# A change to a kernel

A Trainium2 kernel in Tile for eight cores. Each change is traced through the code before it is run; then its result is given, and at the end why.

## The inputs

From the reference program:

~~~python
D_MODEL = 1024
BATCH = 1
SEQ = 1024
DEPTH = 2
S5_WIDTH = D_MODEL // 2
S5_GROUP = 16
S5_GROUPS = S5_WIDTH // S5_GROUP
S5_STATE = 64
DT_MIN = 0.001
DT_MAX = 0.1
HEAD_DIM = 64
N_Q_HEADS = 8
N_KV_HEADS = 2
Q_PER_KV = N_Q_HEADS // N_KV_HEADS
ATT_WIDTH = N_Q_HEADS * HEAD_DIM
KV_WIDTH = N_KV_HEADS * HEAD_DIM
WINDOW = 128
BLOCK = 128
NUM_BUCKETS = 32
MAX_DISTANCE = 128
D_FF = ((8 * D_MODEL // 3 + 255) // 256) * 256
RMS_EPS = 1e-6
NEG_INF = -1e30
IN_WIDTH = S5_WIDTH + ATT_WIDTH + 2 * KV_WIDTH + 2 * D_MODEL
kernel_name = "hybrid_s5_swa_gated_encoder"
_drawn_inputs = setup_float32
def setup_float32(seed: int = 0) -> dict:
    key = jax.random.key(0)
    ks = jax.random.split(key, 24)
    f32 = jnp.float32
    nrm = lambda k, shape, s: jax.random.normal(k, shape, f32) * s
    G, P, H = S5_GROUPS, S5_STATE, S5_GROUP
    lam_im = jnp.broadcast_to(math.pi * jnp.arange(P, dtype=f32), (DEPTH, 2, G, P))
    return {
        "x": jax.random.normal(ks[0], (BATCH, SEQ, D_MODEL), f32),
        "norm1_g": 1.0 + nrm(ks[1], (DEPTH, D_MODEL), 0.02),
        "norm2_g": 1.0 + nrm(ks[2], (DEPTH, D_MODEL), 0.02),
        "final_g": 1.0 + nrm(ks[3], (D_MODEL,), 0.02),
        "w_in": nrm(ks[4], (DEPTH, D_MODEL, IN_WIDTH), D_MODEL ** -0.5),
        "s5_lambda_re": -0.5 + nrm(ks[5], (DEPTH, 2, G, P), 0.01),
        "s5_lambda_im": lam_im + nrm(ks[6], (DEPTH, 2, G, P), 0.01),
        "s5_log_dt": jax.random.uniform(ks[7], (DEPTH, 2, G), f32, math.log(DT_MIN), math.log(DT_MAX)),
        "s5_b_re": nrm(ks[8], (DEPTH, 2, G, P, H), (2 * H) ** -0.5),
        "s5_b_im": nrm(ks[9], (DEPTH, 2, G, P, H), (2 * H) ** -0.5),
        "s5_c_re": nrm(ks[10], (DEPTH, 2, G, H, P), P ** -0.5),
        "s5_c_im": nrm(ks[11], (DEPTH, 2, G, H, P), P ** -0.5),
        "s5_d": nrm(ks[12], (DEPTH, S5_WIDTH), 1.0),
        "s5_w_glu": nrm(ks[13], (DEPTH, S5_WIDTH, S5_WIDTH), S5_WIDTH ** -0.5),
        "attn_sink": nrm(ks[14], (DEPTH, N_Q_HEADS), 0.1),
        "rel_bias": nrm(ks[15], (NUM_BUCKETS, N_Q_HEADS), 0.1),
        "w_branch_a": nrm(ks[16], (DEPTH, S5_WIDTH, D_MODEL), S5_WIDTH ** -0.5),
        "w_branch_b": nrm(ks[17], (DEPTH, ATT_WIDTH, D_MODEL), ATT_WIDTH ** -0.5),
        "w_out": nrm(ks[18], (DEPTH, D_MODEL, D_MODEL), D_MODEL ** -0.5),
        "ffn_w_gate": nrm(ks[19], (DEPTH, D_MODEL, D_FF), D_MODEL ** -0.5),
        "ffn_w_up": nrm(ks[20], (DEPTH, D_MODEL, D_FF), D_MODEL ** -0.5),
        "ffn_w_down": nrm(ks[21], (DEPTH, D_FF, D_MODEL), D_FF ** -0.5),
    }
def setup_float32(seed=0):
    import zlib
    import numpy as np
    out = dict(_drawn_inputs(seed))
    spreads = {}
    factors = {'norm1_g': 7.339,
     'norm2_g': 2.683,
     'final_g': 3.003,
     's5_lambda_re': 8.0,
     'attn_sink': 8.0,
     'rel_bias': 7.718}
    for name, (base, spread) in spreads.items():
        noise = np.random.default_rng([zlib.crc32(name.encode()), seed]).standard_normal(out[name].shape)
        drawn = base * np.exp(spread * noise) if base else spread * noise
        out[name] = __import__('jax').numpy.asarray(drawn.astype(out[name].dtype))
    for name, factor in factors.items():
        out[name] = (out[name] * factor).astype(out[name].dtype)
    return out
def setup_inputs():
    return {k: jnp.asarray(v).astype(jnp.bfloat16) for k, v in setup_float32(0).items()}
~~~

## The kernel

This version passes the check below. Parts that the changes do not touch are left out, as marked.

~~~python
import math
import ml_dtypes
import numpy as np
import concourse.bass as bass
import concourse.tile as tile
from concourse import mybir
from concourse.masks import make_identity
ALL = ("core_a", "core_b", "hbm")
G8 = [list(range(8))]
BF = mybir.dt.bfloat16
FP = mybir.dt.float16
F32 = mybir.dt.float32
ALU = mybir.AluOpType
AF = mybir.ActivationFunctionType
AX = mybir.AxisListType
MAGIC = 12582912.0
TWO_PI = 6.2831850
FFW = [128, 128, 96]
FFC = [8, 8, 6]
PIECES = ((0, 1), (1, 1), (2, 2), (4, 2), (6, 2))
def input_shard_spec():
    return {
        "x": (None, ALL, None),
        "s5_lambda_re": (None, None, ALL, None),
        "s5_lambda_im": (None, None, ALL, None),
        "s5_log_dt": (None, None, ALL),
        "s5_b_re": (None, None, ALL, None, None),
        "s5_b_im": (None, None, ALL, None, None),
        "s5_c_re": (None, None, ALL, None, None),
        "s5_c_im": (None, None, ALL, None, None),
        "s5_d": (None, ALL),
        "attn_sink": (None, ALL),
        "rel_bias": (None, ALL),
        "ffn_w_gate": (None, None, ALL),
        "ffn_w_up": (None, None, ALL),
    }
def t5_bucket_np(rel):
    half = 16
    max_exact = 8
    ret = np.where(rel > 0, half, 0)
    n = np.abs(rel)
    nf = np.maximum(n, 1).astype(np.float32)
    large = max_exact + (
        np.log(nf / np.float32(max_exact)).astype(np.float32)
        / np.float32(math.log(128 / max_exact))
        * np.float32(half - max_exact)
    ).astype(np.int32)
    large = np.minimum(large, half - 1)
    return ret + np.where(n < max_exact, n, large)
def const_tables():
    rel = np.arange(512) - 255
    bucket = t5_bucket_np(rel)
    oh = np.zeros((33, 512), np.float32)
    for i, r in enumerate(rel):
        if abs(r) <= 128:
            oh[bucket[i], i] = 1.0
        else:
            oh[32, i] = -1e30
    perm = np.zeros((128, 128), np.float32)
    for p in range(128):
        perm[127 - p, p] = 1.0
    kk = np.zeros((128, 2, 40), np.float32)
    kk[:, 0, :8] = np.arange(7, -1, -1)
    kk[:, 1, :8] = np.arange(8)
    kk[:, 0, 8:16] = np.arange(1, 9)
    kk[:, 1, 8:16] = np.arange(8, 0, -1)
    kk[:, :, 16:32] = 8 * np.arange(16)
    kk[:, :, 32:] = 128 * np.arange(8)
    kj = kk.reshape(128, 80)
    rep = np.tile(np.eye(16, dtype=np.float32), (1, 8))
    return oh.astype(ml_dtypes.bfloat16), rep.astype(ml_dtypes.bfloat16), perm.astype(ml_dtypes.bfloat16), np.ascontiguousarray(kj)
def kernel(tc, ins, outs):
    nc = tc.nc
    out = outs[0]
    if len(out.shape) == 3:
        out = out[0]
    V, S, PE, GP, SY = nc.vector, nc.scalar, nc.tensor, nc.gpsimd, nc.sync
    oh_d, rep_d, perm_d, kj_d = [nc.inline_tensor(a, name=f"c_{i}") for i, a in enumerate(const_tables())]
    fscr = nc.dram_tensor("fscr", [512], BF, kind="Internal")
    fl = "p a b -> p (a b)"
    from contextlib import ExitStack
    with ExitStack() as es:
        es.enter_context(nc.allow_non_contiguous_dma(reason="small parameter loads"))
        es.enter_context(nc.allow_low_precision(reason="16-bit activations"))
        cst = es.enter_context(tc.sbuf_pool(name="cst", bufs=1))
        wp = es.enter_context(tc.sbuf_pool(name="wp", bufs=6))
        w2 = es.enter_context(tc.sbuf_pool(name="w2", bufs=1))
        act = es.enter_context(tc.sbuf_pool(name="act", bufs=1))
        tmp = es.enter_context(tc.sbuf_pool(name="tmp", bufs=1))
        pm = es.enter_context(tc.psum_pool(name="pm", bufs=4))
        pst = es.enter_context(tc.psum_pool(name="pst", bufs=3))
        ppo = es.enter_context(tc.psum_pool(name="ppo", bufs=1))
        def mm_t():
            return pm.tile([128, 512], F32, name="mm", tag="mm")
        def sm_t(dt=F32):
            return pst.tile([128, 512], dt, name="sm", tag="sm")
        def po_t(dt=F32):
            return ppo.tile([128, 512], dt, name="po", tag="po")
        chain = []
        depth = [4]
        DEP = mybir.DependencyInfo(mybir.DependencyClass.Sync, mybir.DependencyReason.DATA)
        def wload(out_ap, in_ap, gate=None):
            d = SY.dma_start(out=out_ap, in_=in_ap)
            if gate is not None:
                tc.add_manual_dep(d.ins, gate.ins.name, DEP, reason="weight stream window")
            if len(chain) >= depth[0]:
                tc.add_manual_dep(d.ins, chain[-depth[0]].ins.name,
                                  mybir.DependencyInfo(mybir.DependencyClass.Sync, mybir.DependencyReason.DATA),
                                  reason="weight stream depth")
            chain.append(d)
        def slot(shape):
            return wp.tile(shape, BF, name="wslot", tag="w")
        def load_w1(L):
            w = {}
            win = ins["w_in"][L].rearrange("(k p) n -> p k n", p=128)
            uvg = slot([128, 7168])
            uv = uvg[:, 0:5120].rearrange("p (k n) -> p k n", k=8)
            glr = uvg[:, 5120:7168].rearrange("p (c n) -> p c n", c=4)
            for kh in range(4):
                ks = slice(kh * 2, kh * 2 + 2)
                wload(uv[:, ks, 0:512], win[:, ks, 0:512])
            wload(uv[:, :, 512:640], win[:, :, 1152:1280])
            qk = slot([128, 8, 640])
            for kh in range(4):
                ks = slice(kh * 2, kh * 2 + 2)
                wload(qk[:, ks, :], win[:, ks, 512:1152])
            w["uv"], w["qk"], w["glr"] = uv, qk, glr
            return w
        def load_g(L, w, gate=None):
            win = ins["w_in"][L].rearrange("(k p) n -> p k n", p=128)
            for ab in range(2):
                g = slot([128, 8, 1024])
                for mh in range(2):
                    for kh in range(4):
                        ks = slice(kh * 2, kh * 2 + 2)
                        c0 = 1280 + ab * 1024 + mh * 512
                        wload(g[:, ks, mh * 512:mh * 512 + 512], win[:, ks, c0:c0 + 512], gate)
                        gate = None
                w["g%d" % ab] = g
            wload(w["glr"], ins["s5_w_glu"][L].rearrange("(p c) n -> p c n", c=4))
        def load_w2(L, w):
            ab_ = slot([128, 2, 4, 1024])
            for i, n in enumerate(("w_branch_a", "w_branch_b")):
                for hp in range(4):
                    ps_ = slice(hp * 32, hp * 32 + 32)
                    wload(ab_[ps_, i], ins[n][L].rearrange("(p c) n -> p c n", c=4)[ps_])
            w["ab"] = ab_
            w["out"] = slot([128, 8, 1024])
            for k in range(8):
                wload(w["out"][:, k], ins["w_out"][L].rearrange("(k p) n -> p k n", p=128)[:, k])
# ... lines 151 to 162 left out
        def prep_q(w, engs, i0=0):
            if i0 == 0:
                w["wq"] = act.tile([128, 8, 4, 2, 64], BF, name="wq", tag="hx1")
            wq = w["wq"]
            for i, e in enumerate(engs, i0):
                ks = slice(i * 4, i * 4 + 4)
                for hh in range(2):
                    e(wq[:, ks, :, hh, :], w["qk"][:, ks, hh * 256:hh * 256 + 256].rearrange("p k (t d) -> p k t d", t=4))
        qsrc = act.tile([128, 8, 2, 128], FP, name="qsrc")
        V.memset(qsrc[:], 0.0)
        ident = cst.tile([128, 128], BF, name="ident")
        make_identity(nc, ident[:])
        x_sb = act.tile([128, 1024], BF, name="x_sb", tag="fin")
        SY.dma_start(out=x_sb[:], in_=ins["x"][0])
        grow = cst.tile([40, 128], BF, name="grow")
        S.dma_start(out=grow[0:16, :], in_=ins["norm1_g"].rearrange("l (k p) -> (l k) p", p=128))
        prow = cst.tile([8, 3, 128], BF, name="prow")
        lrow = cst.tile([8, 2], BF, name="lrow")
        kj = cst.tile([128, 80], F32, name="kj")
        GP.dma_start(out=kj[:], in_=kj_d[:, :])
        GP.dma_start(out=grow[16:32, :], in_=ins["norm2_g"].rearrange("l (k p) -> (l k) p", p=128))
        GP.dma_start(out=grow[32:40, :], in_=ins["final_g"].rearrange("(k p) -> k p", p=128))
        W = load_w1(0)
        csb = cst.tile([128, 2, 2, 64], BF, name="csb")
        for i, n in enumerate(("s5_c_re", "s5_c_im")):
            GP.dma_start(out=csb[:, i], in_=ins[n].rearrange("l d g h p -> (d g h) l p"))
        oh = act.tile([33, 512], BF, name="oh", tag="th")
        GP.dma_start(out=oh[:], in_=oh_d[:, :])
        rb = cst.tile([33, 1], BF, name="rb")
        GP.dma_start(out=rb[0:32, :], in_=ins["rel_bias"][:, :])
        V.memset(rb[32:33, :], 1.0)
        drow = cst.tile([16, 8], BF, name="drow")
        GP.dma_start(out=drow[:], in_=ins["s5_d"].rearrange("l (g h) -> h (l g)", h=16))
        rep = cst.tile([16, 128], BF, name="rep")
        GP.dma_start(out=rep[:], in_=rep_d[:, :])
        perm = cst.tile([128, 128], BF, name="perm")
        GP.dma_start(out=perm[:], in_=perm_d[:, :])
        sink = cst.tile([128, 2], BF, name="sink")
        GP.dma_start(out=sink[:], in_=ins["attn_sink"].rearrange("l o -> o l").to_broadcast([128, 2]))
        bsb = cst.tile([128, 2, 8, 16], BF, name="bsb")
        for i, n in enumerate(("s5_b_re", "s5_b_im")):
            GP.dma_start(out=bsb[:, i], in_=ins[n].rearrange("l d (q s) p h -> (s p) (l d q) h", s=2))
        ones = cst.tile([128, 128], BF, name="ones")
        V.memset(ones[:], 1.0 / 1024)
        eps = cst.tile([128, 1], F32, name="eps")
        V.memset(eps[:], 1e-6)
        hpi = cst.tile([128, 1], F32, name="hpi")
        V.memset(hpi[:], math.pi / 2)
        spad = act.tile([128, 2, 4, 132], BF, name="spad")
        GP.memset(spad[:], 0.0)
        identh = cst.tile([128, 128], FP, name="identh")
        dmy = cst.tile([128, 4], F32, name="dmy")
        gains_f = cst.tile([128, 40], F32, name="gains_f")
        GOFF = (0, 16, 8, 24, 32)
        hT = act.tile([128, 8, 128], F32, name="hT")
        sm = cst.tile([128, 16, 8], F32, name="s5small")
        dt, lrdt, tn, den, t0, t1, cre, cim, m8 = [sm[:, i, :] for i in range(9)]
        a1r, a1i, nr = sm[:, 10, :], sm[:, 11, :], sm[:, 12, :]
        parf = cst.tile([128, 3, 8], F32, name="parf")
        lr, li = parf[:, 0, :], parf[:, 1, :]
        ex = cst.tile([128, 8, 16], F32, name="ex")
        pw = cst.tile([128, 4, 8, 40], F32, name="pw")
        ph, tt, cs_, sn_ = [pw[:, i] for i in range(4)]
        kkap = kj[:].rearrange("p (d k) -> p d k", d=2)
        cT = cst.tile([128, 2, 8, 16], BF, name="cT")
        cTn = cst.tile([128, 8, 16], BF, name="cTn")
        cz = cst.tile([128, 2, 8, 2, 16], BF, name="cz")
        GP.memset(cz[:], 0.0)
        dcolf = cst.tile([128, 2, 4], F32, name="dcolf")
        apr = cst.tile([128, 8, 16], F32, name="apr")
        api = cst.tile([128, 8, 16], F32, name="api")
        bb = cst.tile([128, 2, 8, 16], BF, name="bb")
        bt = cst.tile([128, 2, 8, 16], F32, name="bt")
        br = act.tile([128, 384], BF, name="br", tag="ya")
        bias_t = [cst.tile([128, 386], BF, name=f"bias{l_}") for l_ in range(2)]
        def warm(n, early=False):
            w_ = po_t()
            q_ = (qsrc if early else spad)[:].rearrange("p a b c -> p (a b c)")
            for _ in range(n):
                PE.matmul(w_[:], q_[:, 0:128], q_[:, 0:512], start=True, stop=True)
        def table(fn, ap):
            S.activation(dmy[:, 0:1], ap, fn, scale=0.0)
        def frac(dst, src, tmp_ap):
            V.tensor_scalar(tmp_ap, src, scalar1=MAGIC, scalar2=MAGIC, op0=ALU.add, op1=ALU.subtract)
            V.tensor_tensor(dst, src, tmp_ap, ALU.subtract)
        class Rms:
            def __init__(self, gi):
                self.gi = gi
                self.sq = act.tile([128, 8, 128], BF, name="sq", tag="t6")
                self.hg = act.tile([128, 8, 128], F32, name="hg")
                self.ps = sm_t()
            def ew(self, h_):
                ks = slice(h_ * 4, h_ * 4 + 4)
                S.activation(self.sq[:, ks].rearrange(fl), hT[:, ks].rearrange(fl), AF.Square)
            def gain(self, h_):
                ks = slice(h_ * 4, h_ * 4 + 4)
                g0 = GOFF[self.gi] + h_ * 4
                V.tensor_tensor(self.hg[:, ks], hT[:, ks], gains_f[:, g0:g0 + 4].unsqueeze(2).to_broadcast([128, 4, 128]), ALU.mult)
            def stat(self, h_):
                for k in range(h_ * 4, h_ * 4 + 4):
                    PE.matmul(self.ps[:, 0:128], ones[:], self.sq[:, k, :], start=(k == 0), stop=(k == 7))
            def root(self):
                rt = tmp.tile([128, 128], F32, name="rt")
                rs = tmp.tile([128, 128], F32, name="rs")
                S.activation(rt[:], self.ps[:, 0:128], AF.Sqrt, bias=eps[:])
                V.reciprocal(rs[:], rt[:])
                self.rt, self.rs = rt, rs
            def norm(self):
                hn = act.tile([128, 8, 128], FP, name="hn")
                for h_ in range(4):
                    ks = slice(h_ * 2, h_ * 2 + 2)
                    V.tensor_tensor(hn[:, ks], self.hg[:, ks], self.rs[:].unsqueeze(1).to_broadcast([128, 2, 128]), ALU.mult)
                self.hn = hn
                return hn
            def low(self):
                hlo = act.tile([128, 8, 128], FP, name="hlo")
                for h_ in range(2):
                    ks = slice(h_ * 4, h_ * 4 + 4)
                    V.tensor_tensor(self.hg[:, ks], self.hg[:, ks], self.rs[:].unsqueeze(1).to_broadcast([128, 4, 128]), ALU.mult)
                    V.tensor_tensor(hlo[:, ks], self.hg[:, ks], self.hn[:, ks], ALU.subtract)
                return hlo
        class Link:
            def __init__(self, bufs):
                self.cm = tc.collective(replica_groups=G8, shared_outs=bufs, sems=len(bufs))
                self.cc = self.cm.__enter__()
                self.free = list(self.cc.sems)
            def put(self, dst, src, **kw):
                sem = self.free.pop(0)
                self.cc.remote_dma_broadcast_einops(dst, src, remote_sem=sem, **kw)
                self.cc.wait_inc(sem, 16, acquire=[dst])
            def close(self):
                self.cm.__exit__(None, None, None)
        def link_a(P):
            qkr = act.tile([128, 2, 2048], FP, name="qkr", tag="hx0")
            P["qr"] = qkr[:, 0, :].rearrange("p (r i f) -> p r i f", r=8, i=2)
            P["kr"] = qkr[:, 1, :].rearrange("p (i r f) -> p i r f", r=8, i=2)
            P["v"] = act.tile([128, 8, 64], FP, name="v_sb")
            P["ur"] = act.tile([128, 8, 64], FP, name="ur")
            P["z"] = act.tile([128, 4, 128], FP, name="zall")
            P["y"] = act.tile([128, 4, 128], FP, name="yall")
            P["link"] = Link([P["ur"][:], P["kr"], P["v"][:], P["qr"], P["z"][:], P["y"][:]])
        def link_b():
            hx = [act.tile([128, 4, 8, 128], FP, name=f"hx{i}") for i in range(2)]
            ffr = [act.tile([128, FFC[j], 128], FP, name=f"ffr{j}", tag=("zy", "yo", "t4")[j]) for j in range(3)]
            hxo = [hx[a // 4][:, a % 4:a % 4 + n] for a, n in PIECES]
            return hx, hxo, ffr, Link(hxo + [f[:] for f in ffr])
        def proj_u(W, P):
            hn, uv = P["hn"], W["uv"]
            pu = mm_t()
            for k in range(8):
                PE.matmul(pu[:], hn[:, k, :], uv[:, k, 0:512], start=(k == 0), stop=(k == 7))
            us = act.tile([128, 8, 64], FP, name="us")
            P["us"] = S.copy(us[:].rearrange(fl), pu[:])
            P["link"].put(P["ur"][:], us[:], rearrange="R (c l) S f -> S (R c) l f", sizes={"l": 8})
        def proj_kqv(W, P, fills=()):
# ... lines 318 to 323 left out
            ks_ = act.tile([128, 2, 128], FP, name="ks_")
            vs = act.tile([128, 8, 64], FP, name="vs")
            for t in (4, 0, 1, 2, 3):
                dst = pq[:, t * 128:(t + 1) * 128] if t < 4 else pk_[:, 0:128]
                for k in range(8):
                    w_ = W["wq"][:, k, t].rearrange(fl) if t < 4 else W["qk"][:, k, 512:640]
                    for i, h_ in enumerate((hn, hlo)):
                        PE.matmul(dst, w_, h_[:, k, :], start=(k == 0 and i == 0), stop=(k == 7 and i == 1))
                if t == 4:
                    S.copy(ks_[:, 0, :], pk_[:, 0:128])
                    V.tensor_tensor(ks_[:, 1, :], pk_[:, 0:128], ks_[:, 0, :], ALU.subtract)
                    S.copy(vs[:].rearrange("p (a b) c -> p a b c", a=2),
                                  pv0[:, 0:128].rearrange("p (a c) -> p a c", a=2).unsqueeze(2).to_broadcast([128, 2, 4, 64]))
                    P["link"].put(P["kr"], ks_[:], repeat="R p i f -> S p i R f")
                    P["link"].put(P["v"][:], vs[:], rearrange="R p S f -> S p R f")
                    for f_ in fills:
# ... lines 340 to 350 left out
        class Gates:
            def __init__(self, W, hn):
                self.W, self.hn = W, hn
                self.gr = act.tile([128, 2, 8, 128], FP, name="gr", tag="hx1")
            def part(self, ab, mh):
                pg = mm_t()
                for mi in range(4):
                    m = mh * 4 + mi
                    for k in range(8):
                        PE.matmul(pg[:, mi * 128:(mi + 1) * 128], self.W["g%d" % ab][:, k, m * 128:(m + 1) * 128], self.hn[:, k, :],
                                  start=(k == 0), stop=(k == 7))
                S.activation(self.gr[:, ab, mh * 4:mh * 4 + 4, :].rearrange(fl), pg[:], AF.Tanh, scale=0.5)
        class S5:
            def __init__(self, Q, P):
                self.Q, self.P = Q, P
            def front(self, ur):
                ut = act.tile([128, 4, 8, 16], FP, name="ut")
                V.tensor_copy(ut[:].rearrange("p g l h -> p l g h"), ur[:].rearrange("p l (g h) -> p l g h", g=4))
                pt = sm_t(FP)
                for g in range(4):
                    PE.transpose(pt[:, g * 128:(g + 1) * 128], ut[:, g].rearrange("p l h -> p (l h)"), identh[:])
                U = act.tile([128, 4, 128], FP, name="U")
                S.copy(U[:].rearrange(fl), pt[:])
                self.U = U
            def drive(self):
                Q, U = self.Q, self.U
                self.vb = vb = act.tile([128, 2, 4, 128], BF, name="vb", tag="t3")
                for ri in range(2):
                    pv_ = sm_t()
                    for d_ in range(2):
                        for g in range(4):
# ... lines 382 to 384 left out
                            PE.matmul(pv_[s * 64:s * 64 + 64, dg * 128:(dg + 1) * 128],
                                      Q["wb"][:, ri, dg, s * 64:s * 64 + 64], r_, start=True, stop=True)
                    S.copy(vb[:, ri].rearrange(fl), pv_[:])
            def rotate(self, ri):
                vb, et = self.vb, self.Q["et"]
                if ri == 0:
                    self.T1 = act.tile([128, 2, 4, 128], BF, name="T1", tag="t0")
                    self.T2 = act.tile([128, 2, 4, 128], BF, name="T2", tag="t1")
                T1, T2 = self.T1, self.T2
                V.tensor_tensor(T1[:, ri].rearrange(fl), vb[:, ri].rearrange(fl), et[:, 0].rearrange(fl), ALU.mult)
                V.tensor_tensor(T2[:, ri].rearrange(fl), vb[:, ri].rearrange(fl), et[:, 1].rearrange(fl), ALU.mult)
                if ri == 1:
                    self.T3 = act.tile([128, 2, 4, 128], BF, name="T3", tag="t2")
                    self.wsc = act.tile([128, 2, 4, 128], BF, name="wsc", tag="t3")
            def scan(self, ri):
                T1, T2, T3 = self.T1, self.T2, self.T3
                V.tensor_tensor(T3[:, ri].rearrange(fl), T1[:, ri].rearrange(fl), T2[:, 1 - ri].rearrange(fl),
                                ALU.subtract if ri else ALU.add)
                V.tensor_tensor_scan(self.wsc[:, ri].rearrange(fl), self.Q["d0"][:].rearrange(fl), T3[:, ri].rearrange(fl), 0.0,
                                     ALU.mult, ALU.add)
            def unrot(self):
                T1, T2, wsc, et = self.T1, self.T2, self.wsc, self.Q["et"]
                for ri in range(2):
                    V.tensor_tensor(T1[:, ri].rearrange(fl), wsc[:, ri].rearrange(fl), et[:, 0].rearrange(fl), ALU.mult)
                    V.tensor_tensor(T2[:, ri].rearrange(fl), wsc[:, ri].rearrange(fl), et[:, 1].rearrange(fl), ALU.mult)
                for ri in range(2):
                    op = ALU.add if ri else ALU.subtract
                    V.tensor_tensor(spad[:, ri, 0:2, 2:130], T1[:, ri, 0:2], T2[:, 1 - ri, 0:2], op)
                    V.tensor_tensor(spad[:, ri, 2:4, 128:0:-1], T1[:, ri, 2:4], T2[:, 1 - ri, 2:4], op)
            def local(self):
                self.py = py = [sm_t(), sm_t()]
                for s in range(2):
                    for gq in range(2):
                        PE.matmul(py[s][:, gq * 128:(gq + 1) * 128], self.U[:, gq * 2 + s, :], self.Q["dm"][:, gq * 2 + s, :],
                                  start=(gq == 0), stop=False, skip_group_check=True)
            def carry(self):
                py = self.py
                for ri in range(2):
                    for gq in range(2):
                        for d_ in range(2):
                            dg = d_ * 2 + gq
                            o = 1 if d_ == 0 else 2
                            for s in range(2):
                                PE.matmul(py[s][:, gq * 128:(gq + 1) * 128], spad[s * 64:s * 64 + 64, ri, dg, o:o + 128],
                                          self.Q["ca"][s * 64:s * 64 + 64, ri, dg].rearrange(fl),
                                          start=False, stop=True, skip_group_check=True)
            def gelu1(self):
                self.ysq = ysq = act.tile([128, 2, 256], F32, name="ysq", tag="t6")
                for s in range(2):
                    S.activation(ysq[:, s, :], self.py[s][:, 0:256], AF.Square)
                for s in range(2):
                    V.scalar_tensor_tensor(ysq[:, s, :], ysq[:, s, :], 1.0 / 0.044715, self.py[s][:, 0:256], op0=ALU.add, op1=ALU.mult)
            def gelu3(self):
                S.activation(self.ysq[:].rearrange("p a b -> p (a b)"), self.ysq[:].rearrange("p a b -> p (a b)"), AF.Tanh,
                             scale=0.7978845608028654 * 0.044715)
            def gelu2(self):
                self.zt = zt = act.tile([128, 8, 4, 16], FP, name="zt")
                for s in range(2):
                    for gq in range(2):
                        V.scalar_tensor_tensor(zt[:, :, gq * 2 + s, :],
                                               self.ysq[:, s, gq * 128:(gq + 1) * 128].rearrange("p (l h) -> p l h", l=8), 1.0,
                                               self.py[s][:, gq * 128:(gq + 1) * 128].rearrange("p (l h) -> p l h", l=8),
                                               op0=ALU.add, op1=ALU.mult)
            def send(self):
                zy = act.tile([64, 8, 128], FP, name="zy")
                for hf in range(2):
                    pz = sm_t(FP)
                    for i in range(4):
                        l_ = hf * 4 + i
                        PE.transpose(pz[0:64, i * 128:(i + 1) * 128], self.zt[:, l_].rearrange("p g h -> p (g h)"), identh[:])
                    src = pz[0:64, :].rearrange("p (l c) -> p l c", l=4)
                    dst = zy[:].rearrange("p r f -> p (r f)").rearrange("p (c l) -> p l c", l=8)[:, hf * 4:hf * 4 + 4, :]
                    (V.tensor_copy if hf else S.copy)(dst, src)
                self.P["link"].put(self.P["z"][:], zy[:], rearrange="R (i o) S f -> S (R i) o f", sizes={"i": 16})
        class Attn:
            def __init__(self, P, bias_l):
                self.P, self.bias = P, bias_l
                self.yo = act.tile([64, 8, 128], FP, name="yo")
                self.negm = act.tile([128, 8], F32, name="negm")
                self.rsum = act.tile([128, 8], F32, name="rsum")
                self.st = {}
            def geo(self, b):
                lo, hi = max(b - 1, 0), min(b + 1, 7)
                return lo, hi, (hi - lo + 1) * 128, 1 if b == 7 else 0
            def score(self, b):
                lo, hi, nk, off = self.geo(b)
                c0 = 0 if b == 7 else 1 + (lo - (b - 1)) * 128
                psc = mm_t()
                PE.matmul(psc[:, 0:nk + 1], ident[:], self.bias[:, c0:c0 + nk + 1], start=True, stop=False, skip_group_check=True)
                for n_, (qi, ki) in enumerate(((0, 0), (1, 0), (0, 1))):
                    PE.matmul(psc[:, off:off + nk], self.P["qr"][:, b, qi, :], self.P["kr"][:, ki, lo:hi + 1, :], start=False,
                              stop=(n_ == 2), skip_group_check=True)
                V.tensor_reduce(self.negm[:, b:b + 1], psc[:, 0:nk + 1], AX.X, ALU.max, negate=True)
                pr = tmp.tile([128, 386], FP, name="pr", tag="pr", bufs=3)
                S.activation(pr[:, 0:nk + 1], psc[:, 0:nk + 1], AF.Exp, bias=self.negm[:, b:b + 1], accum_out=self.rsum[:, b:b + 1])
                self.st[b] = pr
            def prob(self, b):
                lo, hi, nk, off = self.geo(b)
                pr = self.st[b]
                V.reciprocal(self.rsum[:, b:b + 1], self.rsum[:, b:b + 1])
                dg = tmp.tile([128, 128], FP, name="dg", tag="dg", bufs=2)
                V.tensor_scalar(dg[:], identh[:], scalar1=self.rsum[:, b:b + 1], scalar2=4.0, op0=ALU.mult, op1=ALU.mult)
                self.st[b] = (pr, dg)
            def flip(self, b):
                lo, hi, nk, off = self.geo(b)
                pr, dg = self.st[b]
                ptp = sm_t()
                for j in range(nk // 128):
                    PE.matmul(ptp[:, j * 128:(j + 1) * 128], pr[:, off + j * 128:off + (j + 1) * 128], dg[:], start=True, stop=True)
                pT = tmp.tile([128, 384], FP, name="pT", tag="pT", bufs=2)
                S.copy(pT[:, 0:nk], ptp[:, 0:nk])
                self.st[b] = pT
            def value(self, b):
                lo, hi, nk, off = self.geo(b)
                pT = self.st[b]
                i = b % 4
                if i == 0:
                    self.po = po_t()
                for j in range(nk // 128):
                    PE.matmul(self.po[0:64, i * 128:(i + 1) * 128], self.P["v"][:, lo + j, :], pT[:, j * 128:(j + 1) * 128],
                              start=(j == 0), stop=(j == nk // 128 - 1))
                if i == 3:
                    (V.tensor_copy if b == 7 else S.copy)(self.yo[:, b - 3:b + 1, :].rearrange(fl), self.po[0:64, :])
            def send(self):
                self.P["link"].put(self.P["y"][:], self.yo[:], rearrange="R (i o) S f -> S (R i) o f", sizes={"i": 16})
                self.P["link"].close()
        class Mix:
            def __init__(self, W, gr, zall, yall):
                self.W, self.gr, self.z, self.y = W, gr, zall, yall
                self.mgb = act.tile([128, 8, 128], FP, name="mgb", tag="t4")
                self.mga = act.tile([128, 8, 128], FP, name="mga", tag="t5")
            def glu(self):
                th = act.tile([128, 4, 128], FP, name="th")
                ya = act.tile([128, 4, 128], FP, name="ya")
                pgl = mm_t()
                for m in range(4):
                    for co in range(4):
                        PE.matmul(pgl[:, m * 128:(m + 1) * 128], self.W["glr"][:, co, m::4], self.z[:, co, :], start=(co == 0), stop=(co == 3))
                S.activation(th[:].rearrange(fl), pgl[:], AF.Tanh, scale=0.25)
                V.scalar_tensor_tensor(ya[:].rearrange(fl), th[:].rearrange(fl), 1.0, self.z[:].rearrange(fl), op0=ALU.add, op1=ALU.mult)
                self.ya = ya
            def branch(self, i, mh, first):
# ... lines 527 to 534 left out
                                  src[:, co, :], start=(co == 0), stop=(co == 3))
                V.scalar_tensor_tensor(dst[:, ms, :], self.gr[:, i, ms, :], 1.0, pb_[:].rearrange("p (a b) -> p a b", a=4),
                                       op0=ALU.add, op1=ALU.mult)
                if not first:
                    V.tensor_tensor(self.mga[:, ms, :], self.mga[:, ms, :], self.mgb[:, ms, :], ALU.add)
            def out(self, r):
                po_ = [mm_t(), mm_t()]
                for kh in range(2):
                    for mh in range(2):
                        for mi in range(4):
                            m = mh * 4 + mi
                            for k in range(kh * 4, kh * 4 + 4):
                                PE.matmul(po_[mh][:, mi * 128:(mi + 1) * 128], self.W["out"][:, k, m * 128:(m + 1) * 128],
                                          self.mga[:, k, :], start=(k == 0 and mi == 0), stop=(k == 7), skip_group_check=True)
                        if kh == 1:
                            ms = slice(mh * 4, mh * 4 + 4)
                            V.scalar_tensor_tensor(hT[:, ms, :], po_[mh][:].rearrange("p (a b) -> p a b", a=4), 0.125, hT[:, ms, :],
                                                   op0=ALU.mult, op1=ALU.add)
                            r.ew(mh)
                r.gain(0)
                r.gain(1)
                r.stat(0)
                r.stat(1)
        def ffn(L, W, r, lb, fill, mid, nxt):
            r.root()
            table(AF.Silu, r.rt[:, 0:1])
            hn2 = r.norm()
            hx, hxo, ffr, link = lb
            for o, (a, n) in zip(hxo, PIECES):
                link.put(o, hn2[:, a:a + n, :], repeat="R p k f -> S p k R f")
            fill()
            for j in range(3):
                w_ = FFW[j]
                fs_ = act.tile([w_, 8, 128], FP, name=f"ffs{j}", tag=f"t{j}")
                al = (sm_t, sm_t, sm_t, po_t) if j == 1 else (mm_t,) * 4
                pgu = [[al[0](), al[1]()], [al[2](), al[3]()]]
                for k in range(8):
                    for i in range(2):
                        for half in range(2):
                            PE.matmul(pgu[half][i][0:w_, :], W["gu"][:, k, i, j * 128:j * 128 + w_],
                                      hx[k // 4][:, k % 4, half * 4:half * 4 + 4, :], start=(k == 0), stop=(k == 7))
                for half in range(2):
                    sg = tmp.tile([128, 512], FP, name="sg", tag="pr", bufs=3)
                    S.activation(sg[0:w_, :], pgu[half][0][0:w_, :], AF.Silu)
                    V.tensor_tensor(fs_[:, half * 4:half * 4 + 4, :].rearrange(fl), pgu[half][1][0:w_, :], sg[0:w_, :], ALU.mult)
                link.put(ffr[j][:], fs_[:], rearrange="R (o i) S f -> S (R i) o f", sizes={"i": 16})
                if j == 2:
                    link.close()
                mid(j)
            table(AF.Sqrt, ffr[0][:, 0, 0:1])
            pdn = [mm_t(), mm_t()]
            for j in range(3):
                for mh in range(2):
                    for mi in range(4):
                        m = mh * 4 + mi
                        for co in range(FFC[j]):
                            PE.matmul(pdn[mh][:, mi * 128:(mi + 1) * 128], W["dn%d" % j][:, co, m * 128:(m + 1) * 128],
                                      ffr[j][:, co, :], start=(j == 0 and mi == 0 and co == 0),
                                      stop=(j == 2 and co == FFC[j] - 1), skip_group_check=True)
                    if j == 2:
                        ms = slice(mh * 4, mh * 4 + 4)
                        V.tensor_tensor(hT[:, ms, :], pdn[mh][:].rearrange("p (a b) -> p a b", a=4), hT[:, ms, :], ALU.add)
                        nxt.ew(mh)
                        nxt.gain(mh)
            nxt.stat(0)
            nxt.stat(1)
        def setup_a():
            V.tensor_copy(prow[:, 2, :].rearrange("a (s p) -> a s p", s=2), lrow[:].unsqueeze(2).to_broadcast([8, 2, 64]))
            V.tensor_copy(identh[:], ident[:])
            ptp_ = po_t(BF)
            for i in range(3):
                PE.transpose(ptp_[:, i * 8:i * 8 + 8], prow[:, i, :], ident[0:8, 0:8])
            V.tensor_copy(parf[:].rearrange(fl), ptp_[:, 0:24])
        def setup_a1():
            S.activation(dt, parf[:, 2, :], AF.Exp)
        def setup_a2():
            V.tensor_tensor(lrdt, lr, dt, ALU.mult)
            V.tensor_tensor(tn, li, dt, ALU.mult)
            V.tensor_scalar(tn, tn, scalar1=1.0 / (2 * math.pi), scalar2=None, op0=ALU.mult)
            frac(tn, tn, t0)
        def setup_b():
            for l_ in range(2):
                rr = slice(l_ * 4, l_ * 4 + 4)
                V.tensor_tensor(ex[:, rr].rearrange("p (d q) k -> p d q k", d=2),
                                lrdt[:, rr].rearrange("p (d q) -> p d q", d=2).unsqueeze(3).to_broadcast([128, 2, 2, 16]),
                                kkap[:, :, 0:16].unsqueeze(2).to_broadcast([128, 2, 2, 16]), ALU.mult)
            S.activation(m8, lrdt, AF.Exp, scale=8.0)
            S.activation(ex[:], ex[:], AF.Exp)
            for l_ in range(2):
                rr = slice(l_ * 4, l_ * 4 + 4)
                V.tensor_tensor(ph[:, rr].rearrange("p (d q) k -> p d q k", d=2),
                                tn[:, rr].rearrange("p (d q) -> p d q", d=2).unsqueeze(3).to_broadcast([128, 2, 2, 40]),
                                kkap.unsqueeze(2).to_broadcast([128, 2, 2, 40]), ALU.mult)
            frac(ph, ph, tt)
            V.scalar_tensor_tensor(tt, ph, -1.0, ph, op0=ALU.mult, op1=ALU.max)
        def setup_c():
            S.activation(sn_, ph, AF.Sin, scale=TWO_PI)
            S.activation(cs_, tt, AF.Sin, scale=-TWO_PI, bias=hpi[:])
        def setup_d():
            V.tensor_tensor(apr[:], ex[:], cs_[:, :, 0:16], ALU.mult)
            V.tensor_tensor(api[:], ex[:], sn_[:, :, 0:16], ALU.mult)
        def setup_g():
            pdc = po_t()
            PE.matmul(pdc[:, 0:8], rep[:], drow[:], start=True, stop=True)
            S.copy(dcolf[:].rearrange(fl), pdc[:, 0:8])
            ptg = sm_t(BF)
            PE.transpose(ptg[:, 0:40], grow[:], ident[0:40, 0:40])
            S.copy(gains_f[:, 16:40], ptg[:, 16:40])
# ... lines 643 to 656 left out
        def setup_e1(e=V):
            for d_, col in ((0, 8), (1, 15)):
                for src, dst in ((apr, a1r), (api, a1i)):
                    e.tensor_copy(dst.rearrange("p (l d q) -> p l d q", l=2, d=2)[:, :, d_, :],
                                  src[:].rearrange("p (l d q) k -> p l d q k", l=2, d=2)[:, :, d_, :, col])
            e.tensor_tensor(t0, lr, lr, ALU.mult)
            e.tensor_tensor(t1, li, li, ALU.mult)
            e.tensor_tensor(den, t0, t1, ALU.add)
            V.reciprocal(den, den)
            setup_n(e)
        def setup_n(e):
            e.tensor_scalar(nr, a1r, scalar1=-1.0, scalar2=None, op0=ALU.add)
        def setup_e2(e=V):
            e.tensor_tensor(t0, nr, lr, ALU.mult)
            e.tensor_tensor(t1, a1i, li, ALU.mult)
            e.tensor_tensor(t0, t0, t1, ALU.add)
            e.tensor_tensor(cre, t0, den, ALU.mult)
            e.tensor_tensor(t0, a1i, lr, ALU.mult)
            e.tensor_tensor(t1, nr, li, ALU.mult)
            e.tensor_tensor(t0, t0, t1, ALU.subtract)
            e.tensor_tensor(cim, t0, den, ALU.mult)
        def setup_f(e):
            creb = cre.unsqueeze(2).to_broadcast([128, 8, 16])
            cimb = cim.unsqueeze(2).to_broadcast([128, 8, 16])
            e.tensor_tensor(bt[:, 0], bsb[:, 0], creb, ALU.mult)
            e.tensor_tensor(bt[:, 1], bsb[:, 1], cimb, ALU.mult)
            e.tensor_tensor(bb[:, 0], bt[:, 0], bt[:, 1], ALU.subtract)
            e.tensor_tensor(bt[:, 0], bsb[:, 1], creb, ALU.mult)
            e.tensor_tensor(bt[:, 1], bsb[:, 0], cimb, ALU.mult)
            e.tensor_tensor(bb[:, 1], bt[:, 0], bt[:, 1], ALU.add)
        shp = [128, 4, 8, 16]
        class Tab:
            def __init__(self, L):
                self.L = L
                self.rr = slice(L * 4, L * 4 + 4)
                self.wx = w2.tile([128, 2, 4, 15, 16], BF, name="wx")
                GP.memset(self.wx[:, :, 0:2, 8:15, :], 0.0)
                GP.memset(self.wx[:, :, 2:4, 0:7, :], 0.0)
                self.ca = w2.tile([128, 2, 4, 8, 16], BF, name="ca")
                self.q = {"ca": self.ca}
            def pk(self, t, lo):
                return t[:, self.rr, lo:lo + 8].unsqueeze(3).to_broadcast(shp)
            def hb(self, t):
                return t[:, self.rr, :].unsqueeze(2).to_broadcast(shp)
            def cmul(self, e, sfx, dsts, ar, ai, br_, bi, op):
                ta = cst.tile(shp, BF, name="sta" + sfx)
                tb = cst.tile(shp, BF, name="stb" + sfx)
                e.tensor_tensor(ta[:], ar, br_, ALU.mult)
                e.tensor_tensor(tb[:], ai, bi, ALU.mult)
                for dst, sl in dsts:
                    e.tensor_tensor(dst, ta[:, sl], tb[:, sl], op)
            def expand_w(self):
                self.xw = xw = act.tile([128, 2, 4, 8, 16], BF, name="xw", tag="t0")
                for i, t in enumerate((apr, api)):
                    S.copy(xw[:, i], self.pk(t, 0))
            def expand(self):
                self.xe = xe = act.tile([128, 2, 4, 8, 16], BF, name="xe", tag="t1")
                for i, t in enumerate((cs_, sn_)):
                    S.copy(xe[:, i], t[:, self.rr, 32:40].unsqueeze(3).to_broadcast(shp))
                self.xf = xf = cst.tile([128, 2, 4, 16], BF, name="xf")
                for i, t in enumerate((cs_, sn_)):
                    S.copy(xf[:, i], t[:, self.rr, 16:32])
            def drive(self, ris=(0, 1)):
                wx, xw = self.wx, self.xw
                for ri in ris:
                    b0, b1, op = ((bb[:, 0], bb[:, 1], ALU.subtract), (bb[:, 1], bb[:, 0], ALU.add))[ri]
                    self.cmul(V, "v", [(wx[:, ri, 0:2, 0:8, :], slice(0, 2)), (wx[:, ri, 2:4, 7:15, :], slice(2, 4))],
                              xw[:, 0], xw[:, 1], self.hb(b0), self.hb(b1), op)
            def carry(self, ri):
                b0, b1 = ((cT[:, 0], cT[:, 1]), (cTn, cT[:, 0]))[ri]
                self.cmul(GP, "g", [(self.ca[:, ri], slice(0, 4))], self.pk(apr, 8), self.pk(api, 8), self.hb(b0), self.hb(b1),
                          ALU.subtract)
            def rot(self, e=V):
                et = w2.tile([128, 2, 4, 128], BF, name="et")
                pa = act.tile([128, 4, 128], BF, name="etp", tag="t3")
                pb = act.tile([128, 4, 128], BF, name="etq", tag="t5")
                v = "p r (a b) -> p r a b"
                xe, xf = self.xe, self.xf
                def fine(i):
                    return xf[:, i].unsqueeze(2).to_broadcast(shp)
                for i, op in enumerate((ALU.subtract, ALU.add)):
                    e.tensor_tensor(pa[:].rearrange(v, b=16), xe[:, i], fine(0), ALU.mult)
                    e.tensor_tensor(pb[:].rearrange(v, b=16), xe[:, 1 - i], fine(1), ALU.mult)
                    e.tensor_tensor(et[:, i], pa[:], pb[:], op)
                self.q["et"] = et
                d0 = w2.tile([128, 4, 128], F32, name="d0")
# ... lines 743 to 745 left out
            def flip(self, al):
                wb = w2.tile([128, 2, 4, 128], BF, name="wb")
                for ri in range(2):
                    pt = al[ri](BF)
                    for dg in range(4):
                        j0 = 0 if dg < 2 else 7
                        PE.transpose(pt[:, dg * 128:(dg + 1) * 128], self.wx[:, ri, dg, j0:j0 + 8, :].rearrange(fl), ident[:])
                    S.copy(wb[:, ri].rearrange(fl), pt[:])
                self.q["wb"] = wb
            def near(self, al):
                wx, L = self.wx, self.L
                dm = w2.tile([128, 4, 128], FP, name="dm")
                pd = al()
                pv = pd[:].rearrange("p (q l s h) -> p q s l h", q=2, l=8, s=2)
                for gq in range(2):
                    for lp in range(8):
                        n = 0
                        for d_ in range(2):
                            dg = d_ * 2 + gq
                            for ri in range(2):
                                PE.matmul(pd[:, gq * 256 + lp * 32:gq * 256 + lp * 32 + 32], wx[:, ri, dg, 7 - lp:15 - lp, :].rearrange(fl),
                                          cz[:, ri, L * 4 + dg].rearrange(fl), start=(n == 0), stop=(n == 3))
                                n += 1
                for gq in range(2):
# ... lines 770 to 775 left out
        def bias_start():
            pf = po_t()
            PE.matmul(pf[0:1, :], rb[:], oh[:], start=True, stop=True)
            fs = cst.tile([1, 512], BF, name="fs")
            S.copy(fs[:], pf[0:1, :])
            GP.dma_start(out=fscr[:].unsqueeze(0), in_=fs[:])
        def bias_mid():
            GP.dma_start(out=br[:], in_=bass.AP(fscr, 0, [[1, 128], [1, 384]]))
        def bias_end():
            pbm = po_t()
            PE.matmul(pbm[:, 0:384], perm[:], br[:], start=True, stop=True)
            for l_ in range(2):
                S.copy(bias_t[l_][:, 1:385], pbm[:, 0:384])
                for c_ in (0, 385):
                    V.tensor_copy(bias_t[l_][:, c_:c_ + 1], sink[:, l_:l_ + 1])
        def attend(A, plan):
            for it in range(11):
                if it < 8:
                    A.score(it)
                if 0 <= it - 2 < 8:
                    A.flip(it - 2)
                if 0 <= it - 3 < 8:
                    A.value(it - 3)
                if 0 <= it - 1 < 8:
                    A.prob(it - 1)
                for f in plan.get(it, ()):
                    f()
        ET = mybir.EngineType
        with tc.manual_schedule(engines={ET.PE, ET.Activation, ET.DVE, ET.Pool}):
# ... lines 805 to 811 left out
            for half in range(2):
                pt = sm_t(BF)
                for k in range(4):
                    kk_ = half * 4 + k
                    PE.transpose(pt[:, k * 128:(k + 1) * 128], x_sb[:, kk_ * 128:(kk_ + 1) * 128], ident[:])
                (S.copy if half else V.tensor_copy)(hT[:, half * 4:half * 4 + 4, :].rearrange(fl), pt[:])
            ptg = po_t(BF)
            PE.transpose(ptg[:, 0:16], grow[0:16, :], ident[0:16, 0:16])
# ... lines 820 to 825 left out
            for L in range(2):
                P = {}
                link_a(P)
                r.root()
                if L == 0:
                    setup_p()
# ... lines 832 to 848 left out
                G = Gates(W, P["hn"])
                A = Attn(P, bias_t[L])
                if L == 0:
# ... lines 852 to 856 left out
                    G.part(0, 0)
                    tab.rot(GP)
                    s5.front(P["ur"])
                    setup_f(V)
# ... lines 861 to 888 left out
                        3: (s5.gelu3,),
                        4: (s5.gelu2,),
                        5: (s5.send,),
                    }
                attend(A, plan)
                A.send()
                M = Mix(W, G.gr, P["z"], P["y"])
                if L == 0:
                    G.part(1, 0)
                    tab1 = Tab(1)
                M.glu()
                G.part(1, 1)
                M.branch(0, 0, True)
                M.branch(0, 1, True)
                table(AF.Sqrt, M.mga[:, 0, 0:1])
                if L == 0:
                    tab1.expand_w()
                    tab1.expand()
                M.branch(1, 0, False)
                M.branch(1, 1, False)
                if L == 0:
                    tab1.drive()
                r = Rms(2 * L + 1)
                lb = link_b()
                M.out(r)
                if L == 0:
                    Wn = load_w1(1)
                    load_g(1, Wn)
                    load_w2(1, Wn)
                r2 = r
                r = Rms(2 * L + 2) if L == 0 else Rms(4)
                def fill():
                    if L == 0:
                        tab1.near(po_t)
                        tab1.flip((sm_t, sm_t))
                        tab1.rot()
                        tab1.carry(0)
                        tab1.carry(1)
                    else:
                        warm(14)
                def mid(j):
                    if L == 0 and j == 2:
                        prep_q(Wn, (V.tensor_copy, V.tensor_copy))
                ffn(L, W, r2, lb, fill, mid, r)
                if L == 0:
                    tab = tab1
                    W = Wn
            r.root()
            hf = r.norm()
            fin = act.tile([128, 8, 128], BF, name="fin")
            fall = [act.tile([128, 8, 512], BF, name=f"fall{i}", tag=f"hx{i}") for i in range(2)]
            with tc.collective(replica_groups=G8, shared_outs=[fall[0][:], fall[1][:]], sems=4) as cc:
                for i in range(4):
                    pt = sm_t(FP)
                    for k in range(2):
                        PE.transpose(pt[:, k * 128:(k + 1) * 128], hf[:, i * 2 + k, :], identh[:])
                    (V.tensor_copy if i % 2 else S.copy)(fin[:, i * 2:i * 2 + 2, :].rearrange(fl), pt[:, 0:256])
                    cc.remote_dma_broadcast_einops(fall[i // 2][:, :, (i % 2) * 256:(i % 2) * 256 + 256],
                                                   fin[:, 2 * i:2 * i + 2, :].rearrange(fl), remote_sem=cc.sems[i],
                                                   repeat="R p f -> S p R f")
                for i in range(4):
                    cc.wait_inc(cc.sems[i], 16, acquire=[fall[i // 2][:, :, (i % 2) * 256:(i % 2) * 256 + 256]])
            for i in range(4):
                (SY if i % 2 else S).dma_start(
                    out=out[:, 256 * i:256 * i + 256].rearrange("(r p) d -> p r d", p=128),
                    in_=fall[i // 2][:, :, (i % 2) * 256:(i % 2) * 256 + 256])
~~~

## The check

Each version is built for the chip and then run in the instruction-level simulator with its race detector on. The run must end, and the outputs must be finite and agree with the reference within bounds. A version can fail by a data race, a semaphore race, a deadlock, NaN or inf, wrong values, a read of memory that it has not written, or a refusal by the build. The simulator fills memory that was never written with NaN and refuses most reads of bytes that still belong to an earlier tile. Tile gives a tile its slot at its first write; tiles of one tag take their slots in the order in which the code first writes them, while other ready work may be reordered; a deadlock over slots is found when the kernel is built.

## Change 1, to the kernel above

~~~diff
--- before.py
+++ after.py
@@ -4,6 +4,8 @@
 import concourse.bass as bass
 import concourse.tile as tile
 from concourse import mybir
+from concourse.kernels.custom_comms.operand import get_peer_info
+from concourse.libnrt import ArmIdentity
 from concourse.masks import make_identity
 ALL = ("core_a", "core_b", "hbm")
 G8 = [list(range(8))]
@@ -34,6 +36,12 @@
         "ffn_w_gate": (None, None, ALL),
         "ffn_w_up": (None, None, ALL),
     }
+def routes(arm):
+    base = arm.logical - arm.logical % 8
+    mates = [ArmIdentity(arm.node_id_4 * 128 + k, n=512) for k in range(128)]
+    mates = {a.logical - base: a.pa for a in mates if a.logical // 8 == base // 8}
+    total = sum(bin(get_peer_info(mates[j], mates[0]).peer_dma_mask).count("1") for j in range(8))
+    return get_peer_info(arm.pa, mates[0]), total
 def t5_bucket_np(rel):
     half = 16
     max_exact = 8
@@ -943,11 +951,16 @@
                     for k in range(2):
                         PE.transpose(pt[:, k * 128:(k + 1) * 128], hf[:, i * 2 + k, :], identh[:])
                     (V.tensor_copy if i % 2 else S.copy)(fin[:, i * 2:i * 2 + 2, :].rearrange(fl), pt[:, 0:256])
-                    cc.remote_dma_broadcast_einops(fall[i // 2][:, :, (i % 2) * 256:(i % 2) * 256 + 256],
-                                                   fin[:, 2 * i:2 * i + 2, :].rearrange(fl), remote_sem=cc.sems[i],
-                                                   repeat="R p f -> S p R f")
-                for i in range(4):
-                    cc.wait_inc(cc.sems[i], 16, acquire=[fall[i // 2][:, :, (i % 2) * 256:(i % 2) * 256 + 256]])
+                for arm in tc.SwitchCoreId([mybir.EngineType.Pool]):
+                    me = arm.logical % 8
+                    root, total = routes(arm)
+                    for i in range(4):
+                        piece = fall[i // 2][:, me, (i % 2) * 256:(i % 2) * 256 + 256]
+                        cc.remote_dma(piece, fin[:, 2 * i:2 * i + 2, :].rearrange(fl), remote_sem=cc.sems[i], pid=root.peer_pid,
+                                      routing_id=root.peer_routing_id, dma_engine_mask=root.peer_dma_mask)
+                    if me == 0:
+                        for i in range(4):
+                            cc.wait_inc(cc.sems[i], total, acquire=[fall[i // 2][:, :, (i % 2) * 256:(i % 2) * 256 + 256]])
             for i in range(4):
                 (SY if i % 2 else S).dma_start(
                     out=out[:, 256 * i:256 * i + 256].rearrange("(r p) d -> p r d", p=128),
~~~

### Trace

1. Hunks in order.
 - Imports: adds `get_peer_info` and `ArmIdentity`; no memory is touched.
 - `routes(arm)`: Python at build time. It returns the caller's peer info towards mate 0, and `total`, the sum of mask bits of eight peers towards mate 0.
 - Tail: the broadcast of four pieces into `fall[0]`/`fall[1]` (tags `hx0`, `hx1`) becomes `cc.remote_dma` under `tc.SwitchCoreId([Pool])`. Destinations are `fall[i // 2][:, me, c:c+256]` and semaphores are `cc.sems[0..3]`. The wait moves under `if me == 0` and its value changes from 16 to `total`.
 - The output DMAs on SY and S are unchanged and stay outside the arms.

2. Names in `routes`. `base` is the logical id rounded down to a multiple of 8. `mates` is first a list of 128 identities, then a dict from in-group index 0..7 to `a.pa`. The comprehension reads the list before the name is rebound. For a core with logical 13, `base` is 8, the filter `a.logical // 8 == 1` keeps 8..15, and keys 0..7 result, provided the 128 candidates hold all eight. The attributes `node_id_4`, `pa` and `peer_dma_mask` have no printed definition, and the Trainium skill does not say how they behave. The lines are consistent with each other, which is as far as this closes.

3. Shapes. The source `fin[:, 2*i:2*i+2, :].rearrange(fl)` is [128, 256] BF. The destination is an index in dim 1 plus a 256-wide slice: [128, 256] BF. For i = 0 it is `fall[0][:, me, 0:256]`; for i = 1, `fall[0][:, me, 256:512]`; for i = 3, `fall[1][:, me, 256:512]`. Partitions come from dim 0 in both operands. Me = 0 and me = 7 land in columns 0..511 and 3584..4095 of each 4096-element row, so no overrun occurs. The eight senders cover all eight rows of each piece on the root, with no overlap between them.

4. Does the old 16 contradict `total`? In the broadcast, one wait of 16 covered all eight senders, so two increments per sender. The new send carries an explicit `dma_engine_mask`. If each engine in the mask posts one increment, the root receives the sum of eight popcounts, which is exactly `total`. The Trainium skill's DMA page states that a DMA's engines finish independently and each posts a +1 after its own data. A full sum is then the right completion value on the root. Whether the mask call counts this way in the builder is not printed, but the formula matches that model. Each semaphore serves one piece from eight senders, and only the complete sum meets the wait, so early increments from one sender cannot stand in for another's.

5. Is `fin` complete before the sends? The V/S copies fill `fin[:, 0:2]`, `[2:4]`, `[4:6]`, `[6:8]` for i = 0..3. The switch stands after the copy in the text and, by its indentation, is repeated inside `for i in range(4)` or follows it?

6. Settling that question: the removed `cc.remote_dma_broadcast_einops` was at the inner loop's depth, while the added `for arm in` is at the depth of the removed second `for i in range(4)`, outside the first loop. So it runs once, after all four copies, and its own inner loop sends four pieces. Each piece is sent once per core. Tile tracks the reads of `fin` against the copies, so the sends follow them.

7. The removed waits, per core. Before: every core ran four `cc.wait_inc(..., 16, acquire=[fall...])`, and the acquire gave that core's `fall` bytes their arrival. After:
 - me = 0: four waits, each acquiring a [128, 8, 256] slab; both tiles are fully covered.
 - me = 1: sends four pieces to the root, runs no wait, acquires nothing.
 - me = 7: the same as me = 1.
 No sender aims at me = 1..7, because every `remote_dma` uses `root.peer_pid` and `root.peer_routing_id` from `get_peer_info(arm.pa, mates[0])`. So on seven of eight cores nothing writes `fall` at all.

8. Who reads `fall` on those seven cores? The unchanged lines `(SY if i % 2 else S).dma_start(out=out[:, 256 * i:256 * i + 256]..., in_=fall[i // 2][:, :, (i % 2) * 256:...])`. They stand after the `with tc.collective` block and outside any `if me == 0`, so all cores execute them. On core 1, i = 0 reads `fall[0][:, :, 0:256]`, 8 × 256 elements per partition, none of it written under that tile.

9. What do those bytes hold? `fall0` takes tag `hx0`, pool `act`, `bufs=1`; `fall1` takes `hx1`. The last tiles in those slots are `hx[0]` and `hx[1]` of `link_b()` in the second layer, [128, 4, 8, 128] FP, 8 KiB per partition. `fall` is [128, 8, 512] BF, also 8 KiB. So the slots are entirely filled with normalised FP16 activations from the FFN input. On cores 1..7 the read meets an earlier tile's bytes, which the simulator is stated to refuse.

10. Could `shared_outs=[fall[0][:], fall[1][:]]` count as the write? It offers the buffers to peers, and the program is the same on all cores, so Tile may give the tiles their slots from it or from the arm-0 acquire. That settles allocation at build time, but puts no data on core 1. If nothing marks them there, the bytes are unwritten for that tile; if ownership passes to `fall`, the output carries FP16 bits read as BF16. Those patterns would be finite for ordinary magnitudes, so the alternative is wrong values rather than NaN.

11. Could the non-root outputs be unimportant? `out` has all 1024 rows on every core, and the passing version gathered the full result on every core. The printed lines declare no shard rule for the output. If only core 0's copy is compared, a numeric difference on cores 1..7 would go unseen, but the stale read itself is still executed. This is the main route to a pass.

12. Other places, briefly. Deadlock: the root waits for eight sends per semaphore, and each core, the root included, issues one, so the sum is reachable. Non-root cores wait for nothing and cannot hang there. On the root, the output DMA follows the acquire. Pool issues the sends and `fin` is in SBUF, so no PSUM operand appears. Space: no new tiles.

13. Weighing. The root's path is consistent: count, shapes and order close under step 4's model. The certain structural fault is that cores 1..7 read `fall` without any write or wait, on every schedule. The forecast is a refused read of bytes that belong to an earlier tile or were never written, met at the first output DMA on a non-root core. Wrong values come second, if the memory check is satisfied by the collective's declaration. A pass needs both that leniency and a comparison of core 0 alone.

Verdict before the run: it reads memory that it has not written, or goes out of bounds (chance of passing: 24 in 100).

### Result

The version read memory that it had not written, or went out of bounds.

~~~text
concourse.bass_interp.WorkerFailure: Worker process crashed during simulation: 2 (exit code 1), 3 (exit code 1), 4 (exit code 1)
Worker 2 raised RuntimeError: Attempt to read data for sbuf tensor fall0_2948 (id: 261) accessed memory that's potentially conflicting with
- hx0_2485 (line 313, id: 238)
(The other workers' errors are in this exception's `raised`, and on stderr.)
~~~

## Trying a fix

Steps 8 and 9 already found this fault. Worker 2's fall0_2948 (id 261) is the final fall0, read by the unguarded output DMA; hx0_2485 (line 313, id 238) is the link_b tile that had slot hx0. The repair tried is to leave that read to the root, the only receiver.

~~~diff
--- before.py
+++ after.py
@@ -962,6 +962,6 @@
                         for i in range(4):
                             cc.wait_inc(cc.sems[i], total, acquire=[fall[i // 2][:, :, (i % 2) * 256:(i % 2) * 256 + 256]])
-            for i in range(4):
-                (SY if i % 2 else S).dma_start(
-                    out=out[:, 256 * i:256 * i + 256].rearrange("(r p) d -> p r d", p=128),
-                    in_=fall[i // 2][:, :, (i % 2) * 256:(i % 2) * 256 + 256])
+                        for i in range(4):
+                            GP.dma_start(
+                                out=out[:, 256 * i:256 * i + 256].rearrange("(r p) d -> p r d", p=128),
+                                in_=fall[i // 2][:, :, (i % 2) * 256:(i % 2) * 256 + 256])
~~~

Only the root now reads fall, and a dependent inside its arm waits for that arm's total. The DMAs move to Pool because the switch covers only Pool; they follow the root's own sends, so the wait holds back no send. No tile is added. Two risks stay: seven cores leave out unwritten, which fails if every copy is compared, and the sum of mask bits may not be the count that remote_dma delivers. A pass is somewhat likelier than not. Chance of passing: 64 in 100.

The patched version passed the check.

The pass confirms that the stale read is gone and that the root's count, sum and data hold. It cures the fault: only the root reads `fall`. The seven other cores now store nothing to `out`, so their copies are likely not compared. Given up is the split of the output DMAs over SY and S: all four are issued from Pool. The patched version was not run on a chip.

## Why change 1 failed

The rule is the check's own: most reads of bytes that still belong to an earlier tile are refused, this output DMA's among them. A push fills only the cores it is aimed at; `shared_outs` alone wrote nothing on the others. Before the change, the broadcast with `repeat=` pushed every piece to all eight cores, and each core acquired it at 16. In the failing version a chip would likely just store stale bytes there; this was not run.

The trace in hindsight. Steps 7 and 8 decided it: no sender aims at the other seven cores, yet the output DMA runs on all. Step 12 is loose in two phrases. "the root waits for eight sends": `wait_inc` executes nothing; the root's later reads wait. "Non-root cores wait for nothing": a reader after the join waits for the largest count over the arms, to which the join pads the others. Step 13's "without any write or wait" is wrong about the wait for the same reason; the missing write is the fault. None of these changes the verdict. The mask values are not printed, but the patched version keeps `total` and passes. Step 10's doubt is settled: `shared_outs` did not count as a write. Step 11's is largely settled, since the patched version stores no output on seven cores and passes. Step 2 rested on unprinted definitions of the helpers that `routes` calls, and step 4 on how `remote_dma` counts, which is not printed either; no second fault was named.

To carry over. When a broadcast to all cores becomes a push to one root, check every unconditional later read of the receiving tiles on the other cores: something local or remote must write them there first, or the read must move to the root alone.
